# A change to a kernel

A Trainium2 kernel in raw Bass for eight cores. Each change is traced through the code before it is run; then its result is given, and at the end why.

## The reference

~~~python
import jax, jax.numpy as jnp
from jax import lax
import numpy as np
D_MODEL = 2048
BATCH = 16
SEQ = 2048
DEPTH = 2
D_MIX = D_MODEL
GROUP_DIM = 128
N_GROUPS = D_MIX // GROUP_DIM
MLA_WIDTH = D_MIX // 2
V_HEAD_DIM = 128
MLA_HEADS = MLA_WIDTH // V_HEAD_DIM
QK_NOPE_DIM = 128
QK_ROPE_DIM = 64
Q_LORA_RANK = 512
KV_LORA_RANK = 512
ROPE_THETA = 10000.0
Q_BLOCK = 128
CONF_WIDTH = D_MIX // 4
CONF_KERNEL = 31
SC_WIDTH = D_MIX - MLA_WIDTH - CONF_WIDTH
SC_KERNEL = 3
D_FF = 256 * ((8 * D_MODEL // 3 + 255) // 256)
IN_WIDTH = Q_LORA_RANK + KV_LORA_RANK + QK_ROPE_DIM + 2 * CONF_WIDTH + 3 * SC_WIDTH
RMS_EPS = 1e-6
LN_EPS = 1e-5
kernel_name = "hymba_mla_conformer_shortconv_macaron"
def rms_norm(x, g):
    xf = x.astype(jnp.float32)
    y = xf * lax.rsqrt(jnp.mean(xf * xf, axis=-1, keepdims=True) + RMS_EPS)
    return (y * g.astype(jnp.float32)).astype(x.dtype)
def layer_norm(x, g, b):
    xf = x.astype(jnp.float32)
    mu = jnp.mean(xf, axis=-1, keepdims=True)
    d = xf - mu
    var = jnp.mean(d * d, axis=-1, keepdims=True)
    return (d * lax.rsqrt(var + LN_EPS) * g.astype(jnp.float32) + b.astype(jnp.float32)).astype(x.dtype)
def swiglu(x, w_gate, w_up, w_down):
    return (jax.nn.silu(x @ w_gate) * (x @ w_up)) @ w_down
def causal_depthwise_conv(x, w):
    k, c = w.shape
    return lax.conv_general_dilated(
        x, w[:, None, :], window_strides=(1,), padding=[(k - 1, 0)],
        dimension_numbers=("NWC", "WIO", "NWC"), feature_group_count=c)
def rope_tables(seq):
    inv = 1.0 / (ROPE_THETA ** (jnp.arange(0, QK_ROPE_DIM, 2, dtype=jnp.float32) / QK_ROPE_DIM))
    ang = jnp.arange(seq, dtype=jnp.float32)[:, None] * inv[None, :]
    return jnp.cos(ang), jnp.sin(ang)
def apply_rope(x, cos, sin):
    xf = x.astype(jnp.float32)
    half = xf.shape[-1] // 2
    x1, x2 = xf[..., :half], xf[..., half:]
    return jnp.concatenate([x1 * cos - x2 * sin, x2 * cos + x1 * sin], axis=-1).astype(x.dtype)
def mla(c_q, c_kv, k_rope, q_norm, w_uq, kv_norm, w_ukv, cos, sin):
    b, s, _ = c_q.shape
    q = (rms_norm(c_q, q_norm) @ w_uq).reshape(b, s, MLA_HEADS, QK_NOPE_DIM + QK_ROPE_DIM)
    q_nope = q[..., :QK_NOPE_DIM]
    q_rope = apply_rope(q[..., QK_NOPE_DIM:], cos[:, None, :], sin[:, None, :])
    k_rope = apply_rope(k_rope, cos, sin)
    kv = (rms_norm(c_kv, kv_norm) @ w_ukv).reshape(b, s, MLA_HEADS, QK_NOPE_DIM + V_HEAD_DIM)
    k_nope, v = kv[..., :QK_NOPE_DIM], kv[..., QK_NOPE_DIM:]
    scale = (QK_NOPE_DIM + QK_ROPE_DIM) ** -0.5
    outs = []
    for i in range(s // Q_BLOCK):
        q0, q1 = i * Q_BLOCK, (i + 1) * Q_BLOCK
        sc = (jnp.einsum("bqhd,bkhd->bhqk", q_nope[:, q0:q1], k_nope[:, :q1])
              + jnp.einsum("bqhr,bkr->bhqk", q_rope[:, q0:q1], k_rope[:, :q1]))
        sc = sc.astype(jnp.float32) * scale
        qpos = q0 + jnp.arange(Q_BLOCK)[:, None]
        kpos = jnp.arange(q1)[None, :]
        sc = jnp.where(kpos <= qpos, sc, -jnp.inf)
        p = jax.nn.softmax(sc, axis=-1).astype(v.dtype)
        outs.append(jnp.einsum("bhqk,bkhd->bqhd", p, v[:, :q1]))
    o = jnp.concatenate(outs, axis=1)
    return o.reshape(b, s, MLA_HEADS * V_HEAD_DIM)
def conformer_conv(a, g, dw_w, dw_b, ln_g, ln_b):
    u = a * jax.nn.sigmoid(g)
    u = causal_depthwise_conv(u, dw_w) + dw_b
    u = layer_norm(u, ln_g, ln_b)
    return jax.nn.silu(u)
def short_conv(b_gate, c_gate, xs, w):
    return b_gate * causal_depthwise_conv(c_gate * xs, w)
def setup_inputs(seed: int = 0) -> dict:
    key = jax.random.key(seed)
    ks = jax.random.split(key, 24)
    f32 = jnp.float32
    L = DEPTH
    def w(k, shape, fan_in):
        return jax.random.normal(k, shape, f32) * (fan_in ** -0.5)
    def gain(k, shape):
        return 1.0 + 0.02 * jax.random.normal(k, shape, f32)
    def small(k, shape):
        return 0.02 * jax.random.normal(k, shape, f32)
    return {
        "x": jax.random.normal(ks[0], (BATCH, SEQ, D_MODEL), f32),
        "ffn1_norm": gain(ks[1], (L, D_MODEL)),
        "ffn1_w_gate": w(ks[2], (L, D_MODEL, D_FF), D_MODEL),
        "ffn1_w_up": w(ks[3], (L, D_MODEL, D_FF), D_MODEL),
        "ffn1_w_down": w(ks[4], (L, D_FF, D_MODEL), D_FF),
        "mix_norm": gain(ks[5], (L, D_MODEL)),
        "w_in": w(ks[6], (L, D_MODEL, IN_WIDTH), D_MODEL),
        "q_norm": gain(ks[7], (L, Q_LORA_RANK)),
        "w_uq": w(ks[8], (L, Q_LORA_RANK, MLA_HEADS * (QK_NOPE_DIM + QK_ROPE_DIM)), Q_LORA_RANK),
        "kv_norm": gain(ks[9], (L, KV_LORA_RANK)),
        "w_ukv": w(ks[10], (L, KV_LORA_RANK, MLA_HEADS * (QK_NOPE_DIM + V_HEAD_DIM)), KV_LORA_RANK),
        "conf_dw_w": w(ks[11], (L, CONF_KERNEL, CONF_WIDTH), CONF_KERNEL),
        "conf_dw_b": small(ks[12], (L, CONF_WIDTH)),
        "conf_ln_g": gain(ks[13], (L, CONF_WIDTH)),
        "conf_ln_b": small(ks[14], (L, CONF_WIDTH)),
        "sc_w": w(ks[15], (L, SC_KERNEL, SC_WIDTH), SC_KERNEL),
        "mix_out_norm": gain(ks[16], (L, N_GROUPS, GROUP_DIM)),
        "w_o": w(ks[17], (L, D_MIX, D_MODEL), D_MIX),
        "ffn2_norm": gain(ks[18], (L, D_MODEL)),
        "ffn2_w_gate": w(ks[19], (L, D_MODEL, D_FF), D_MODEL),
        "ffn2_w_up": w(ks[20], (L, D_MODEL, D_FF), D_MODEL),
        "ffn2_w_down": w(ks[21], (L, D_FF, D_MODEL), D_FF),
        "final_norm": gain(ks[22], (D_MODEL,)),
    }
def reference(x, ffn1_norm, ffn1_w_gate, ffn1_w_up, ffn1_w_down, mix_norm, w_in,
              q_norm, w_uq, kv_norm, w_ukv, conf_dw_w, conf_dw_b, conf_ln_g, conf_ln_b,
              sc_w, mix_out_norm, w_o, ffn2_norm, ffn2_w_gate, ffn2_w_up, ffn2_w_down,
              final_norm):
    b, s, _ = x.shape
    cos, sin = rope_tables(s)
    widths = [Q_LORA_RANK, KV_LORA_RANK, QK_ROPE_DIM, CONF_WIDTH, CONF_WIDTH, SC_WIDTH, SC_WIDTH, SC_WIDTH]
    split_at = [int(v) for v in np.cumsum(widths)[:-1]]
    h = x
    for l in range(DEPTH):
        h = h + 0.5 * swiglu(rms_norm(h, ffn1_norm[l]), ffn1_w_gate[l], ffn1_w_up[l], ffn1_w_down[l])
        z = rms_norm(h, mix_norm[l]) @ w_in[l]
        c_q, c_kv, k_rope, conf_a, conf_g, sc_b, sc_c, sc_x = jnp.split(z, split_at, axis=-1)
        o_mla = mla(c_q, c_kv, k_rope, q_norm[l], w_uq[l], kv_norm[l], w_ukv[l], cos, sin)
        o_conf = conformer_conv(conf_a, conf_g, conf_dw_w[l], conf_dw_b[l], conf_ln_g[l], conf_ln_b[l])
        o_sc = short_conv(sc_b, sc_c, sc_x, sc_w[l])
        y = jnp.concatenate([o_mla, o_conf, o_sc], axis=-1).reshape(b, s, N_GROUPS, GROUP_DIM)
        y = rms_norm(y, mix_out_norm[l]).reshape(b, s, D_MIX)
        h = h + y @ w_o[l]
        h = h + 0.5 * swiglu(rms_norm(h, ffn2_norm[l]), ffn2_w_gate[l], ffn2_w_up[l], ffn2_w_down[l])
    return rms_norm(h, final_norm)
~~~

## The kernel

This version passes the check below. Parts that the changes do not touch are left out, as marked.

~~~python
import numpy as np
from contextlib import ExitStack
import concourse.bass as bass
import concourse.mybir as mybir
from concourse.bass_utils import run_bass_kernel_spmd
F32 = mybir.dt.float32
BF16 = mybir.dt.bfloat16
ALU = mybir.AluOpType
AF = mybir.ActivationFunctionType
D = 2048
KC = 16
DFF = 5632
FC = 44
NPART = 4
FPP = 11
T = 512
H = 8
NS = 6
NH = 5
NHO = 2
RMS_EPS = 1e-6
# ... lines 22 to 28 stand in the diff
    'win': (29, 2048), 'uq': (8, 1024), 'ukv': (8, 1024), 'wo': (16, 2048),
    'g2': (44, 2048), 'u2': (44, 2048), 'd2': (64, 1408),
}
CAST_N = 4
class Sched:
# ... lines 34 to 42 left out
        self.res = {}
# ... lines 44 to 58 left out
    def _wait(self, eng, stamp):
        sem, key, val, peng = stamp
        if peng == eng:
            if eng == 'pe':
                return
        if val <= 0 or self.seen[eng].get(key, 0) >= val:
            return
        self.h[eng].wait_ge(sem, val)
        self.nwait += 1
        self.seen[eng][key] = val
    def _deps(self, eng, reads, writes):
        need = {}
        def add(stamp):
            k = stamp[1]
            if k not in need or need[k][2] < stamp[2]:
                need[k] = stamp
# ... lines 75 to 85 left out
        for s in need.values():
            self._wait(eng, s)
# ... lines 88 to 96 left out
    def _stamp(self, eng):
        return (self.sem[eng], self.semkey[eng], self.cnt[eng], eng)
    def op(self, eng, name, kw, reads=(), writes=()):
# ... lines 100 to 105 left out
    def mm(self, groups, reads=(), writes=()):
        self._deps('pe', reads, writes)
        ins = None
        for out, pairs, start, stop in groups:
            n = len(pairs)
            for i, (l, r) in enumerate(pairs):
                ins = self.nc.tensor.matmul(out, l, r, start=(start and i == 0), stop=(stop and i == n - 1))
                self.ninst += 1
        self.cnt['pe'] += 1
        ins.then_inc(self.sem['pe'], 1)
        self._commit(self._stamp('pe'), 'pe', reads, writes)
    def dma(self, q, out, in_, reads=(), writes=(), semname='d', serialize=True, commit=True):
        ds = self.dsem.get(semname)
        if ds is None:
            ds = [self._newsem(semname), 0]
            self.dsem[semname] = ds
        if serialize and ds[1] > 0:
            self._wait(q, (ds[0], semname, ds[1], 'dma'))
# ... lines 124 to 128 left out
        stamp = (ds[0], semname, ds[1], 'dma')
        if commit:
            self._commit(stamp, 'dma:' + semname, reads, writes)
        return stamp
    def wait_all_dma(self, eng):
        for name, ds in self.dsem.items():
            if ds[1] > 0:
                self._wait(eng, (ds[0], name, ds[1], 'dma'))
class Step:
    __slots__ = ('loads', 'fn', 'w', 'rel')
    def __init__(self, fn, loads=(), w=0.0, rel=None):
        self.loads = list(loads)
# ... lines 141 to 146 stand in the diff
    out = []
    acc = 0.0
# ... lines 149 to 157 left out
def build(nL, nS, S):
    nc = bass.Bass("TRN2", target_bir_lowering=False, dynamic_dma_scratch_size=8192)
    NT = S // T
    NKB = S // 128
    NV = nS * NT
    NPAR = nL * NPL + 16
    xT = nc.dram_tensor("xT", [NV * KC * 128, T], F32, kind="ExternalInput").ap()
    outT = nc.dram_tensor("outT", [NV * KC * 128, T], F32, kind="ExternalOutput").ap()
    hd = {'x': xT, 'out': outT}
# ... lines 167 to 173 stand in the diff
    wsrc, wdst = {}, {}
    for k, (nsl, W) in KINDS.items():
        wsrc[k] = nc.dram_tensor("w_" + k, [nL * nsl * 128, W], F32, kind="ExternalInput").ap()
        wdst[k] = nc.dram_tensor("b_" + k, [nL * nsl * 128, W], BF16, kind="Internal").ap()
    par_d = nc.dram_tensor("par", [128, NPAR], F32, kind="ExternalInput").ap()
    cst_d = nc.dram_tensor("cst", [128, S], F32, kind="ExternalInput").ap()
    msk_d = nc.dram_tensor("msk", [128, 128], F32, kind="ExternalInput").ap()
    dmat_d = nc.dram_tensor("dmat", [128, 128], F32, kind="ExternalInput").ap()
    with ExitStack() as stack:
        def sb(name, shape, dt):
# ... lines 184 to 190 stand in the diff
        ones = sb("ones", [128, 128], BF16)
        mask = sb("mask", [128, 128], BF16)
        dmat = sb("dmat_sb", [128, 128], F32)
        hin = sb("hin", [128, NH, T], F32)
        hout = sb("hout", [128, NHO, T], F32)
        accM = sb("accM", [128, T], F32)
        accS = sb("accS", [128, T], F32)
        sqt = sb("sqt", [128, 2, T], F32)
        lnt = sb("lnt", [128, T], F32)
        rsM = sb("rsM", [128, T], F32)
# ... lines 201 to 207 stand in the diff
        ubuf = sb("ubuf", [128, 4, T + 32], F32)
        uh = sb("uh", [128, 4, 32], F32)
        cacc = sb("cacc", [128, 4, T], F32)
        mbuf = sb("mbuf", [128, T + 4], F32)
# ... lines 212 to 218 stand in the diff
        krT = sb("krT", [128, S], BF16)
# ... lines 220 to 225 stand in the diff
        c32 = kvb[:, 0:4 * T].rearrange("p (a b) -> p a b", b=T)
        KVW = 4 * HS
# ... lines 228 to 231 left out
        def vkeys(i, a, b):
            return ovl((2 * i + 1) * HS + a // 2, (2 * i + 1) * HS + b // 2)
# ... lines 234 to 239 stand in the diff
            v = rot.get(name, 0)
            rot[name] = v + 1
            return v % n
# ... lines 243 to 249 left out
        def act(out, in_, func, reads, writes, **kw):
            sch.op('act', 'activation', dict(out=out, in_=in_, func=func, **kw), reads, writes)
        def tt(out, in0, in1, op, reads, writes, eng='dve'):
            sch.op(eng, 'tensor_tensor', dict(out=out, in0=in0, in1=in1, op=op), reads, writes)
        def stt(out, in0, scalar, in1, op0, op1, reads, writes):
            sch.op('dve', 'scalar_tensor_tensor',
                   dict(out=out, in0=in0, scalar=scalar, in1=in1, op0=op0, op1=op1), reads, writes)
# ... lines 257 to 260 left out
            sch.op('dve', 'tensor_scalar', kw, reads, writes)
# ... lines 262 to 267 stand in the diff
            nsl, W = KINDS[kind]
            si = nxt('slot', NS)
            r0 = (l * nsl + idx) * 128
# ... lines 271 to 306 stand in the diff
        def rstd_from(ps_ap, pkey, out_ap, okey, scale, eps):
            act(lnt[:, :], ps_ap, AF.Ln, [pkey], ['lnt'], scale=scale, bias=eps)
            act(out_ap, lnt[:, :], AF.Exp, ['lnt'], [okey], scale=-0.5)
        def fin2(bank, rs, rkey, i):
            sch.mm([(ps[:, bank, :], [(ones[:, :], smb[:, i, :])], True, True)],
# ... lines 312 to 321 stand in the diff
        class FFN:
            def __init__(self, which, l, s, t):
# ... lines 324 to 329 left out
                else:
# ... lines 331 to 336 stand in the diff
                if self.src == 'x':
                    for kc in range(KC):
                        st.append(Step(lambda i, kc=kc: sumsq(hin[:, i, :], ('hin', i), accP, 'accP', kc == 0),
                                       [('h', 'x', v, kc)]))
# ... lines 341 to 352 stand in the diff
                            [('hin', i), rk, 'par'], [('xnM', kc)])
# ... lines 354 to 360 left out
                    def g(sl, f=f, box=box):
                        b = bankM()
                        box['g'] = b
                        sch.mm([(ps[:, b, :], [(slots[:, sl, kc * 128:(kc + 1) * 128], xnM[:, kc, :])
                                               for kc in range(KC)], True, True)],
                               reads=[('slot', sl)] + xkM, writes=[('ps', b)])
                        gi = f % 2
                        act(sgt[:, gi, :], ps[:, b, :], AF.Tanh, [('ps', b)], [('sg', gi)], scale=0.5)
                        stt(sgt[:, gi, :], sgt[:, gi, :], 1.0, ps[:, b, :], ALU.add, ALU.mult,
                            [('ps', b), ('sg', gi)], [('sg', gi)])
                    def u(sl, f=f, box=box):
                        b = bankM()
                        sch.mm([(ps[:, b, :], [(slots[:, sl, kc * 128:(kc + 1) * 128], xnM[:, kc, :])
                                               for kc in range(KC)], True, True)],
                               reads=[('slot', sl)] + xkM, writes=[('ps', b)])
                        gi = f % 2
                        tt(actb[:, f, :], ps[:, b, :], sgt[:, gi, :], ALU.mult,
                           [('ps', b), ('sg', gi)], [('act', f)])
# ... lines 379 to 381 left out
            def dn(self):
                st = []
                gk, uk, dk = self.k
                for dc in range(KC):
                    box = {}
                    for q in range(NPART):
                        def d(sl, *hi, dc=dc, q=q, box=box):
# ... lines 389 to 391 left out
                            sch.mm([(ps[:, b, :], [(slots[:, sl, i * 128:(i + 1) * 128], actb[:, q * FPP + i, :])
                                                   for i in range(FPP)], q == 0, q == NPART - 1)],
                                   reads=[('slot', sl)] + [('act', q * FPP + i) for i in range(FPP)],
# ... lines 395 to 400 stand in the diff
                                sumsq(hout[:, o, :], ('hout', o), accM, 'accM', dc == 0)
                                hstore(self.dst, self.v, dc, o)
                        ld = [('w', dk, self.l, q * 16 + dc)]
# ... lines 404 to 407 left out
            def post(self):
# ... lines 409 to 415 stand in the diff
                    for kc in range(KC):
                        def f(i, kc=kc):
                            o = nxt('hout', NHO)
                            stt(hout[:, o, :], hin[:, i, :], pc(fcol + kc), rsP[:, :], ALU.mult, ALU.mult,
                                [('hin', i), 'rsP', 'par'], [('hout', o)])
# ... lines 421 to 429 stand in the diff
            sch.mm([(ps[:, 3, :], [(ones[:, :], sqb[:, i, :])], True, True)],
# ... lines 431 to 434 left out
        def mix_steps(l, s, t):
# ... lines 436 to 444 left out
            def add(fn, loads=(), n=0, rel=None):
                if n:
                    def g(*a):
                        fn(*a)
                        bg(n)
                    st.append(Step(g, loads, 0.0, rel))
# ... lines 451 to 457 stand in the diff
                    sch.op('dve', 'memset', dict(ap=mh[:, :, :], constant=0.0), [], [('mh', j) for j in range(4)])
            add(a0)
            for k2 in range(KC // 2):
                def f(i0, i1, k2=k2):
                    for i, kc in ((i0, 2 * k2), (i1, 2 * k2 + 1)):
                        stt(xnS[:, kc, :], hin[:, i, :], pc(base + 16 + kc), rsS[:, :], ALU.mult, ALU.mult,
                            [('hin', i), 'rsS', 'par'], [('xnS', kc)])
# ... lines 465 to 497 left out
                    def f(sl, j=j):
                        b = win(sl)
                        act(c32[:, j, :], ps[:, b, :], AF.Copy, [('ps', b)], ckeys(j))
                        act(lnb[:, j, :], ps[:, b, :], AF.Square, [('ps', b)], [('lnb', j)])
# ... lines 502 to 527 left out
            for j in range(4):
# ... lines 529 to 546 left out
                def fb(sl, j=j, box=box):
                    b = win(sl)
                    a2, a2k = box['a2']
                    tt(c32[:, j, :], ps[:, b, :], a2, ALU.mult, [('ps', b), a2k], ckeys(j))
# ... lines 551 to 560 stand in the diff
                    i = box['i']
                    sch.mm([(ps[:, 3, :], [(ones[:, :], sqb[:, i, :])], True, True)],
                           reads=[('sqb', i), 'ones'], writes=[('ps', 3)])
# ... lines 564 to 571 stand in the diff
            def proj(h):
                i = h % 2
                r0 = (par2 * H + h) * 128
# ... lines 575 to 584 stand in the diff
                    sch.mm([(ps[:, 3, :], [(slots[:, sl, kc * 256:kc * 256 + 128], cn[:, 0, kc, :]) for kc in range(4)],
# ... lines 586 to 593 left out
                def p2(sl):
                    box['s'] = sl
                    sch.mm([(ps[:, 3, :], [(slots[:, sl, kc * 256:kc * 256 + 128], cn[:, 1, kc, :]) for kc in range(4)],
# ... lines 597 to 603 stand in the diff
                    sch.mm([(ps[:, 3, tb * 128:(tb + 1) * 128],
                             [(cn[:, 1, kc, tb * 128:(tb + 1) * 128], slots[:, sl, kc * 256 + 128:kc * 256 + 256])
                              for kc in range(4)], True, True) for tb in range(4)],
# ... lines 607 to 613 stand in the diff
                add(p1, (), 2, rel=[lq])
# ... lines 615 to 637 left out
            def PV(ix):
# ... lines 639 to 643 left out
                sch.mm([(ps[:, 6, qlo:T], [(Vb[i][:, kb * 128:(kb + 1) * 128], P[:, pi, 0:N])], kb == 0, kb == NK - 1),
                        (ps[:, 7, qlo:T], [(ones[:, :], P[:, pi, 0:N])], kb == 0, kb == NK - 1)],
                       reads=[('p', pi), 'ones'] + vkeys(i, kb * 128, (kb + 1) * 128),
                       writes=[('ps', 6), ('ps', 7)])
            proj(0)
            proj(1)
            add(lambda: S_(0), (), 2)
            add(lambda: S_(1), (), 2)
            def ln_steps():
# ... lines 653 to 663 left out
                def c3():
# ... lines 665 to 671 left out
                    rstd_from(ta, tk, rsG, 'rsG', 1.0, LN_EPS)
# ... lines 673 to 680 stand in the diff
                        ts(cacc[:, j, :], cacc[:, j, :], pc(base + 184 + j), pc(base + 188 + j), ALU.mult, ALU.add,
# ... lines 682 to 684 left out
                        stt(cacc[:, j, :], ta, 1.0, cacc[:, j, :], ALU.add, ALU.mult, [tk, ('cacc', j)], [('cacc', j)])
# ... lines 686 to 695 stand in the diff
                box = {}
# ... lines 697 to 706 left out
                    group_norm_b(i, oa, ok, h, base + 204 + h)
# ... lines 708 to 716 stand in the diff
            for dc in range(KC):
                def fo(sl, i, dc=dc):
# ... lines 719 to 724 left out
                    hstore('b', v, dc, o)
# ... lines 726 to 732 stand in the diff
        sch.dma('pool', out=mask[:, :], in_=msk_d[:, :], writes=['mask'], semname='c1')
        sch.dma('pool', out=dmat[:, :], in_=dmat_d[:, :], writes=['dmat'], semname='c2')
        for l in range(nL):
            c0 = l * NPL + 56
            ts(par[:, c0:c0 + 124], par[:, c0:c0 + 124], 0.5, None, ALU.mult, None, ['par'], ['par'])
# ... lines 738 to 754 stand in the diff
            gu = F.gu()
# ... lines 756 to 759 left out
            dn = F.dn()
            pr = ffns[n + 1].prep() if n + 1 < len(ffns) else []
# ... lines 762 to 786 stand in the diff
                for i in range(n):
                    wready[(kind, l, i0 + i)] = st_
            return Step(f)
        def casts(kinds, l):
            ls = [[cast_step(k, l, i0) for i0 in range(0, KINDS[k][0], CAST_N)] for k in kinds]
            out = []
            for i in range(max(len(x) for x in ls)):
                for x in ls:
# ... lines 795 to 819 stand in the diff
            plan.append(s_)
            plan += after[i]
        seqW, seqH = [], []
        for si, s_ in enumerate(plan):
            for x in s_.loads:
                (seqW if x[0] == 'w' else seqH).append(x)
        st8 = dict(w=0, h=0, uw=0, uh=0)
        gotW, gotH = [], []
# ... lines 828 to 842 stand in the diff
                    assert iw < len(gotW), x
# ... lines 844 to 870 left out
def prep_shared(inp, nL, S):
# ... lines 872 to 890 left out
    NPAR = nL * NPL + 16
    par = np.zeros((128, NPAR), np.float32)
# ... lines 893 to 922 left out
def run(inputs, nL, n_cores, nS, S, core_ids=None, trace=False):
# ... lines 924 to 931 left out
        xs = x[c * nS:(c + 1) * nS]
# ... lines 933 to 936 left out
    res = run_bass_kernel_spmd(nc, in_maps, core_ids=(core_ids or list(range(n_cores))), trace=trace)
# ... lines 938 to 944 left out
    out, _ = run(inputs, nL=2, n_cores=8, nS=2, S=2048)
    return out
~~~

## The check

Each version is built for the chip and then run in the instruction-level simulator with its race detector on. The run must end, and the outputs must be finite and agree with the reference within bounds. A version can fail by a data race, a semaphore race, a deadlock, NaN or inf, wrong values, a read of memory that it has not written, or a refusal by the build. The simulator fills memory that was never written with NaN and refuses most reads of bytes that still belong to an earlier tile.

## Change 1, to the kernel above

~~~diff
--- before.py
+++ after.py
@@ -22,7 +22,7 @@
 LN_EPS = 1e-5
 SCALE = float(192 ** -0.5)
 NPL = 220
-LAG = 4
+LAG = 6
 MM = 0.216
 KINDS = {
     'g1': (44, 2048), 'u1': (44, 2048), 'd1': (64, 1408),
@@ -141,6 +141,15 @@
         self.fn = fn
         self.w = w
         self.rel = [x for x in self.loads if x[0] == 'w'] if rel is None else rel
+def bisect(xs, x):
+    lo, hi = 0, len(xs)
+    while lo < hi:
+        m = (lo + hi) // 2
+        if xs[m] <= x:
+            lo = m + 1
+        else:
+            hi = m
+    return max(0, lo - 2)
 def spread(base, extra, lo=0.0, hi=1.0):
     n = len(extra)
     tot = sum(s.w for s in base)
@@ -167,7 +176,7 @@
     for n in ('a', 'b', 'c'):
         hd[n] = nc.dram_tensor("h" + n, [NV * KC * 128, T], F32, kind="Internal").ap()
     rsd = {}
-    for n in ('a', 'c'):
+    for n in ('a', 'b', 'c'):
         rsd[n] = nc.dram_tensor("rs" + n, [NV * 128, T], F32, kind="Internal").ap()
     kscr = nc.dram_tensor("kscr", [2 * H * 128, S], BF16, kind="Internal").ap()
     vscr = nc.dram_tensor("vscr", [2 * H * 128, S], BF16, kind="Internal").ap()
@@ -184,7 +193,7 @@
             return stack.enter_context(nc.sbuf_tensor(name, shape, dt))
         xnM = sb("xnM", [128, KC, T], BF16)
         xnS = sb("xnS", [128, KC, T], BF16)
-        actb = sb("actb", [128, FC, T], BF16)
+        actf = sb("actf", [128, FC * T // 2], F32)
         sgt = sb("sgt", [128, 2, T], F32)
         slots = sb("slots", [128, NS, 2048], BF16)
         par = sb("par_sb", [128, NPAR], F32)
@@ -201,7 +210,6 @@
         rsS = sb("rsS", [128, T], F32)
         smb = sb("smb", [128, 3, T], BF16)
         accP = sb("accP", [128, T], F32)
-        rsW = sb("rsW", [128, T], F32)
         rsP = sb("rsP", [128, T], F32)
         rsGt = sb("rsG", [128, T], F32)
         cs = sb("cs_sb", [128, T], F32)
@@ -212,7 +220,7 @@
         mh = sb("mh", [128, 4, 2], F32)
         cn = sb("cn", [128, 2, 4, T], BF16)
         lnb = sb("lnb", [128, 4, T], BF16)
-        sqb = sb("sqb", [128, 2, T], BF16)
+        sqb = sb("sqb", [128, 3, T], BF16)
         qT = sb("qT", [128, 2, T], BF16)
         qrT = sb("qrT", [128, 2, T], BF16)
         kvb = sb("kvb", [128, 4 * S // 2], F32)
@@ -220,6 +228,7 @@
         P = sb("P", [128, 3, T], BF16)
         tmpt = sb("tmpt", [128, 4, T], F32)
         ps = stack.enter_context(nc.psum_tensor("ps", [128, 8, 512], F32))
+        actb = actf[:, :].bitcast(BF16).rearrange("p (f t) -> p f t", t=T)
         HS = S // 2
         Kb = [kvb[:, (2 * i) * HS:(2 * i + 1) * HS].bitcast(BF16) for i in range(2)]
         Vb = [kvb[:, (2 * i + 1) * HS:(2 * i + 2) * HS].bitcast(BF16) for i in range(2)]
@@ -234,6 +243,18 @@
         def ckeys(j):
             return ovl(j * T, (j + 1) * T)
         yT = xnS
+        big = [(kvb[:, i * T:(i + 1) * T], [('kv', 2 * i), ('kv', 2 * i + 1)]) for i in range(4 * HS // T)]
+        big += [(cacc[:, j, :], [('cacc', j)]) for j in range(4)]
+        big += [(tmpt[:, j, :], [('tmp', j)]) for j in range(4)]
+        big += [(ubuf[:, j, 0:T], [('ub', j)]) for j in range(4)]
+        act2 = []
+        for ap, ks in big:
+            hb = ap.bitcast(BF16)
+            act2.append((hb[:, 0:T], ks[0]))
+            act2.append((hb[:, T:2 * T], ks[-1]))
+        act2 += [(cn[:, a, j, :], ('cn', a, j)) for a in range(2) for j in range(4)]
+        act2 += [(krT[:, i * T:(i + 1) * T], ('kr', i)) for i in range(S // T)]
+        act2 += [(qT[:, i, :], ('q', i)) for i in range(2)] + [(qrT[:, i, :], ('qr', i)) for i in range(2)]
         sch = Sched(nc, stack)
         rot = {}
         def nxt(name, n):
@@ -262,6 +283,8 @@
         def pc(c):
             return par[:, c:c + 1]
         wready = {}
+        wbq = []
+        pes = []
         produced = set()
         staged = set()
         def wload(kind, l, idx):
@@ -271,36 +294,43 @@
             if (kind, l, idx) in staged:
                 sch.dma('pool', out=slots[:, si, 0:W], in_=wsrc[kind][r0:r0 + 128, :],
                         writes=[('slot', si)], semname="sslot%d" % si)
-                wready[(kind, l, idx)] = sch.dma(
-                    'sp', out=wdst[kind][r0:r0 + 128, :], in_=slots[:, si, 0:W],
-                    reads=[('slot', si)], semname="wb%d" % (si % 3))
                 staged.discard((kind, l, idx))
+                def wb():
+                    wready[(kind, l, idx)] = sch.dma(
+                        'sp', out=wdst[kind][r0:r0 + 128, :], in_=slots[:, si, 0:W],
+                        reads=[('slot', si)], semname="wb%d" % (si % 3))
+                wbq.append(wb)
+                if len(wbq) > 3:
+                    wbq.pop(0)()
             else:
+                while wbq:
+                    wbq.pop(0)()
                 sch._wait('sp', wready[(kind, l, idx)])
                 sch.dma('sp', out=slots[:, si, 0:W], in_=wdst[kind][r0:r0 + 128, :],
                         writes=[('slot', si)], semname="slot%d" % si)
             return si
         def wok(kind, l, idx):
-            return (kind, l, idx) in staged or (kind, l, idx) in wready
+            return (kind, l, idx) in staged or (kind, l, idx) in wready or len(wbq) > 0
         def hload(buf, v, kc):
             i = nxt('hin', NH)
             r0 = (v * KC + kc) * 128
-            sch.dma('sp', out=hin[:, i, :], in_=hd[buf][r0:r0 + 128, :],
+            sch.dma('pool', out=hin[:, i, :], in_=hd[buf][r0:r0 + 128, :],
                     reads=[('hd', buf, v, kc)], writes=[('hin', i)], semname="hin%d" % i)
             return i
         def hok(buf, v, kc):
             return buf == 'x' or (buf, v, kc) in produced
         def hstore(buf, v, kc, i):
             r0 = (v * KC + kc) * 128
-            sch.dma('sp', out=hd[buf][r0:r0 + 128, :], in_=hout[:, i, :],
+            sch.dma('pool', out=hd[buf][r0:r0 + 128, :], in_=hout[:, i, :],
                     reads=[('hout', i)], writes=[('hd', buf, v, kc)], semname="hout%d" % i)
             produced.add((buf, v, kc))
         def sumsq(src, skey, acc, akey, first):
+            sk = skey if isinstance(skey, list) else [skey]
             if first:
-                act(acc[:, :], src, AF.Square, [skey], [akey])
+                act(acc[:, :], src, AF.Square, sk, [akey])
             else:
                 i = nxt('sqt', 2)
-                act(sqt[:, i, :], src, AF.Square, [skey], [('sqt', i)])
+                act(sqt[:, i, :], src, AF.Square, sk, [('sqt', i)])
                 tt(acc[:, :], acc[:, :], sqt[:, i, :], ALU.add, [akey, ('sqt', i)], [akey])
         def fin1(acc, akey, i):
             act(smb[:, i, :], acc[:, :], AF.Copy, [akey], [('smb', i)])
@@ -312,10 +342,11 @@
                    reads=[('smb', i), 'ones'], writes=[('ps', bank)])
             rstd_from(ps[:, bank, :], ('ps', bank), rs[:, :], rkey, 1.0 / D, RMS_EPS)
         def rs_store(buf, v, rs, rkey):
-            sch.dma('sp', out=rsd[buf][v * 128:(v + 1) * 128, :], in_=rs[:, :],
+            sch.dma('pool', out=rsd[buf][v * 128:(v + 1) * 128, :], in_=rs[:, :],
                     reads=[rkey], writes=[('rsd', buf, v)], semname="rst_" + buf)
         def rs_load(buf, v, rs, rkey):
-            sch.dma('sp', out=rs[:, :], in_=rsd[buf][v * 128:(v + 1) * 128, :],
+            assert ('rsd', buf, v) in sch.res, (buf, v)
+            sch.dma('pool', out=rs[:, :], in_=rsd[buf][v * 128:(v + 1) * 128, :],
                     reads=[('rsd', buf, v)], writes=[rkey], semname="rld_" + str(rkey))
         xkM = [('xnM', kc) for kc in range(KC)]
         xkS = [('xnS', kc) for kc in range(KC)]
@@ -331,6 +362,7 @@
                     self.src, self.dst = 'b', 'c'
                 self.gcol = l * NPL + (0 if which == 1 else 32)
                 self.last = which == 2 and l == nL - 1
+                self.final = self.last and self.v == NV - 1
             def prep(self):
                 st = []
                 v = self.v
@@ -341,12 +373,10 @@
                     st.append(Step(lambda: fin1(accP, 'accP', 0)))
                     st.append(Step(lambda: None))
                     st.append(Step(lambda: fin2(bankM(), rsM, 'rsM', 0)))
-                elif self.src == 'c':
-                    st.append(Step(lambda: rs_load('c', v, rsM, 'rsM')))
+                else:
+                    st.append(Step(lambda: rs_load(self.src, v, rsM, 'rsM')))
                     st.append(Step(lambda: None))
-                else:
-                    st.append(Step(lambda: None))
-                rs, rk = (rsM, 'rsM') if self.which == 1 else (rsW, 'rsW')
+                rs, rk = rsM, 'rsM'
                 for kc in range(KC):
                     def f(i, kc=kc):
                         stt(xnM[:, kc, :], hin[:, i, :], pc(self.gcol + kc), rs[:, :], ALU.mult, ALU.mult,
@@ -395,6 +425,12 @@
                                    writes=[('ps', b)])
                             if q == NPART - 1:
                                 i = hi[0]
+                                if self.final:
+                                    ba, bk = big[dc]
+                                    stt(ba, ps[:, b, :], 0.25, hin[:, i, :], ALU.mult, ALU.add,
+                                        [('ps', b), ('hin', i)], bk)
+                                    sumsq(ba, bk, accM, 'accM', dc == 0)
+                                    return
                                 o = nxt('hout', NHO)
                                 stt(hout[:, o, :], ps[:, b, :], 0.25, hin[:, i, :], ALU.mult, ALU.add,
                                     [('ps', b), ('hin', i)], [('hout', o)])
@@ -409,7 +445,16 @@
                 st = [Step(lambda: fin1(accM, 'accM', 1))]
                 st.append(Step(lambda: None))
                 st.append(Step(lambda: fin2(bankM(), rsP, 'rsP', 1)))
-                if not self.last:
+                if self.final:
+                    fcol = nL * NPL
+                    for kc in range(KC):
+                        def f(kc=kc):
+                            ba, bk = big[kc]
+                            stt(ba, ba, pc(fcol + kc), rsP[:, :], ALU.mult, ALU.mult, bk + ['rsP', 'par'], bk)
+                            r0 = (self.v * KC + kc) * 128
+                            sch.dma('sp', out=outT[r0:r0 + 128, :], in_=ba, reads=bk, semname="fin%d" % (kc % 8))
+                        st.append(Step(f))
+                elif not self.last:
                     st.append(Step(lambda: rs_store(self.dst, self.v, rsP, 'rsP')))
                 else:
                     fcol = nL * NPL
@@ -421,9 +466,121 @@
                             hstore('out', self.v, kc, o)
                         st.append(Step(f, [('h', self.dst, self.v, kc)]))
                 return st
+        class Joint:
+            last = False
+            def __init__(self, l, va, vb, first):
+                self.l, self.v, self.first = l, (va, vb), first
+                self.gcol = l * NPL
+            def prep(self):
+                st = []
+                XN = ((xnM, 'xnM'), (xnS, 'xnS'))
+                for z in range(2):
+                    v = self.v[z]
+                    if self.first:
+                        def ld(z=z, v=v):
+                            for kc in range(KC):
+                                r0 = (v * KC + kc) * 128
+                                a, k = self.xbuf(z, kc)
+                                sch.dma('sp', out=a, in_=xT[r0:r0 + 128, :], writes=k, semname="x%d" % (kc % 8))
+                        st.append(Step(ld))
+                for z in range(2):
+                    v = self.v[z]
+                    for kc in range(KC):
+                        if self.first:
+                            def f(kc=kc, z=z):
+                                a, k = self.xbuf(z, kc)
+                                sumsq(a, k, accP, 'accP', kc == 0)
+                            st.append(Step(f))
+                        else:
+                            st.append(Step(lambda i, kc=kc: sumsq(hin[:, i, :], ('hin', i), accP, 'accP', kc == 0),
+                                           [('h', 'x', v, kc)]))
+                    st.append(Step(lambda: fin1(accP, 'accP', 0)))
+                    if not self.first:
+                        st.append(Step(lambda: None))
+                    st.append(Step(lambda: fin2(3, rsM, 'rsM', 0)))
+                    xn, xk = XN[z]
+                    for kc in range(KC):
+                        if self.first:
+                            def f(kc=kc, z=z, xn=xn, xk=xk):
+                                a, k = self.xbuf(z, kc)
+                                stt(xn[:, kc, :], a, pc(self.gcol + kc), rsM[:, :], ALU.mult, ALU.mult,
+                                    k + ['rsM', 'par'], [(xk, kc)])
+                            st.append(Step(f))
+                        else:
+                            def f(i, kc=kc, xn=xn, xk=xk):
+                                stt(xn[:, kc, :], hin[:, i, :], pc(self.gcol + kc), rsM[:, :], ALU.mult, ALU.mult,
+                                    [('hin', i), 'rsM', 'par'], [(xk, kc)])
+                            st.append(Step(f, [('h', 'x', v, kc)]))
+                return st
+            def xbuf(self, z, kc):
+                if z == 0:
+                    return actf[:, kc * T:(kc + 1) * T], [('act', 2 * kc), ('act', 2 * kc + 1)]
+                return big[kc]
+            def ab(self, z, f):
+                if z == 0:
+                    return actb[:, f, :], ('act', f)
+                return act2[f]
+            def gu(self):
+                st = []
+                XN = ((xnM, xkM), (xnS, xkS))
+                for f in range(FC):
+                    def g(sl, f=f):
+                        for z in range(2):
+                            xn, xk = XN[z]
+                            b = nxt('J', 8)
+                            sch.mm([(ps[:, b, :], [(slots[:, sl, kc * 128:(kc + 1) * 128], xn[:, kc, :])
+                                                   for kc in range(KC)], True, True)],
+                                   reads=[('slot', sl)] + xk, writes=[('ps', b)])
+                            act(sgt[:, z, :], ps[:, b, :], AF.Tanh, [('ps', b)], [('sg', z)], scale=0.5)
+                            stt(sgt[:, z, :], sgt[:, z, :], 1.0, ps[:, b, :], ALU.add, ALU.mult,
+                                [('ps', b), ('sg', z)], [('sg', z)])
+                    def u(sl, f=f):
+                        for z in range(2):
+                            xn, xk = XN[z]
+                            b = nxt('J', 8)
+                            sch.mm([(ps[:, b, :], [(slots[:, sl, kc * 128:(kc + 1) * 128], xn[:, kc, :])
+                                                   for kc in range(KC)], True, True)],
+                                   reads=[('slot', sl)] + xk, writes=[('ps', b)])
+                            a, k = self.ab(z, f)
+                            tt(a, ps[:, b, :], sgt[:, z, :], ALU.mult, [('ps', b), ('sg', z)], [k])
+                    st.append(Step(g, [('w', 'g1', self.l, f)], 32 * MM))
+                    st.append(Step(u, [('w', 'u1', self.l, f)], 32 * MM))
+                return st
+            def dn(self):
+                st = []
+                for dc in range(KC):
+                    bb = (4 + 2 * (dc % 2), 5 + 2 * (dc % 2))
+                    for q in range(NPART):
+                        def d(sl, *hi, dc=dc, q=q, bb=bb):
+                            for z in range(2):
+                                b = bb[z]
+                                ks = [self.ab(z, q * FPP + i) for i in range(FPP)]
+                                sch.mm([(ps[:, b, :], [(slots[:, sl, i * 128:(i + 1) * 128], ks[i][0])
+                                                       for i in range(FPP)], q == 0, q == NPART - 1)],
+                                       reads=[('slot', sl)] + [k for _, k in ks], writes=[('ps', b)])
+                                if q == NPART - 1:
+                                    i = hi[z]
+                                    o = nxt('hout', NHO)
+                                    stt(hout[:, o, :], ps[:, b, :], 0.25, hin[:, i, :], ALU.mult, ALU.add,
+                                        [('ps', b), ('hin', i)], [('hout', o)])
+                                    sumsq(hout[:, o, :], ('hout', o), (accM, accS)[z], ('accM', 'accS')[z], dc == 0)
+                                    hstore('a', self.v[z], dc, o)
+                        ld = [('w', 'd1', self.l, q * 16 + dc)]
+                        if q == NPART - 1:
+                            ld += [('h', 'x', self.v[0], dc), ('h', 'x', self.v[1], dc)]
+                        st.append(Step(d, ld, 2 * FPP * MM))
+                return st
+            def post(self):
+                st = []
+                for z in range(2):
+                    st.append(Step(lambda z=z: fin1((accM, accS)[z], ('accM', 'accS')[z], 1 + z)))
+                for z in range(2):
+                    st.append(Step(lambda z=z: fin2(3, rsP, 'rsP', 1 + z)))
+                    st.append(Step(lambda z=z: rs_store('a', self.v[z], rsP, 'rsP')))
+                return st
         rsG = rsGt[:, :]
         def group_norm_a(src, skey):
-            i = nxt('sqb', 2)
+            i = nxt('sqb', 3)
             act(sqb[:, i, :], src, AF.Square, [skey], [('sqb', i)])
             return i
         def group_norm_b(i, src, skey, yc, gcol, eps=RMS_EPS):
@@ -451,7 +608,7 @@
                 else:
                     st.append(Step(fn, loads, 0.0, rel))
             def a0():
-                sch.dma('sp', out=cs[:, :], in_=cst_d[:, g0:g0 + T], writes=['cs'], semname='tab')
+                sch.dma('pool', out=cs[:, :], in_=cst_d[:, g0:g0 + T], writes=['cs'], semname='tab')
                 rs_load('a', v, rsS, 'rsS')
                 if t == 0:
                     sch.op('dve', 'memset', dict(ap=uh[:, :, :], constant=0.0), [], [('uh', j) for j in range(4)])
@@ -551,10 +708,11 @@
                 add(fc, [('w', 'win', l, 17 + j)], 2)
                 add(fx, [('w', 'win', l, 21 + j)], 2)
                 add(fb, [('w', 'win', l, 25 + j)], 2)
+            gas, gbs = [], []
             for j in range(4):
                 box = {}
                 def ga(j=j, box=box):
-                    i = nxt('sqb', 2)
+                    i = nxt('sqb', 3)
                     act(sqb[:, i, :], c32[:, j, :], AF.Square, ckeys(j), [('sqb', i)])
                     box['i'] = i
                 def gb(j=j, box=box):
@@ -564,8 +722,10 @@
                     rstd_from(ps[:, 3, :], ('ps', 3), rsG, 'rsG', 1.0 / 128, RMS_EPS)
                     stt(yT[:, 12 + j, :], c32[:, j, :], pc(base + 204 + 12 + j), rsG, ALU.mult, ALU.mult,
                         ckeys(j) + ['rsG', 'par'], [('xnS', 12 + j)])
-                add(ga, (), 2)
-                add(gb, (), 2)
+                gas.append(ga)
+                gbs.append(gb)
+            for x in (gas[0], gas[1], gbs[0], gas[2], gbs[1], gas[3], gbs[2], gbs[3]):
+                add(x, (), 2)
             NK = 4 * t + 4
             cqk = [('cn', 0, kc) for kc in range(4)]
             ckk = [('cn', 1, kc) for kc in range(4)]
@@ -575,10 +735,10 @@
                 box = {}
                 def p0(sl):
                     if t > 0:
-                        sch.dma('sp', out=Kb[i][:, 0:g0], in_=kscr[r0:r0 + 128, 0:g0],
+                        sch.dma('pool', out=Kb[i][:, 0:g0], in_=kscr[r0:r0 + 128, 0:g0],
                                 reads=[('kd', par2, h, x) for x in range(t)], writes=kkeys(i, 0, g0),
                                 semname="kl%d" % i)
-                        sch.dma('sp', out=Vb[i][:, 0:g0], in_=vscr[r0:r0 + 128, 0:g0],
+                        sch.dma('pool', out=Vb[i][:, 0:g0], in_=vscr[r0:r0 + 128, 0:g0],
                                 reads=[('vd', par2, h, x) for x in range(t)], writes=vkeys(i, 0, g0),
                                 semname="vl%d" % i)
                     box['s'] = sl
@@ -597,7 +757,7 @@
                              True, True)], reads=[('slot', sl)] + ckk, writes=[('ps', 3)])
                     act(Kb[i][:, g0:g0 + T], ps[:, 3, :], AF.Copy, [('ps', 3)], kkeys(i, g0, g0 + T))
                     if t < NT - 1:
-                        sch.dma('sp', out=kscr[r0:r0 + 128, g0:g0 + T], in_=Kb[i][:, g0:g0 + T],
+                        sch.dma('pool', out=kscr[r0:r0 + 128, g0:g0 + T], in_=Kb[i][:, g0:g0 + T],
                                 reads=kkeys(i, g0, g0 + T), writes=[('kd', par2, h, t)], semname="ks%d" % i)
                 def p3():
                     sl = box['s']
@@ -607,7 +767,7 @@
                            reads=[('slot', sl)] + ckk, writes=[('ps', 3)])
                     act(Vb[i][:, g0:g0 + T], ps[:, 3, :], AF.Copy, [('ps', 3)], vkeys(i, g0, g0 + T))
                     if t < NT - 1:
-                        sch.dma('sp', out=vscr[r0:r0 + 128, g0:g0 + T], in_=Vb[i][:, g0:g0 + T],
+                        sch.dma('pool', out=vscr[r0:r0 + 128, g0:g0 + T], in_=Vb[i][:, g0:g0 + T],
                                 reads=vkeys(i, g0, g0 + T), writes=[('vd', par2, h, t)], semname="vs%d" % i)
                 lq, lkv = ('w', 'uq', l, h), ('w', 'ukv', l, h)
                 add(p0, [lq], 2, rel=[])
@@ -673,8 +833,11 @@
                     for j in range(4):
                         tt(cacc[:, j, :], cacc[:, j, :], rsG, ALU.mult, [('cacc', j), 'rsG'], [('cacc', j)])
                 add(c0)
+                add(lambda: None)
                 add(c1)
+                add(lambda: None)
                 add(c3)
+                c4s, c5s = [], []
                 for j in range(4):
                     box = {}
                     def c4(j=j, box=box):
@@ -686,10 +849,15 @@
                         box['i'] = group_norm_a(cacc[:, j, :], ('cacc', j))
                     def c5(j=j, box=box):
                         group_norm_b(box['i'], cacc[:, j, :], ('cacc', j), 8 + j, base + 204 + 8 + j, 4.0 * RMS_EPS)
-                    add(c4)
-                    add(c5)
+                    c4s.append(c4)
+                    c5s.append(c5)
+                for x in (c4s[0], c4s[1], None, c5s[0], c4s[2], c5s[1], c4s[3], c5s[2], None, c5s[3]):
+                    add(x if x else (lambda: None))
+            late = []
             for ix in range(len(flat)):
                 h, kb = flat[ix]
+                if kb == 3 and late:
+                    add(late.pop(0), (), 2)
                 if kb < NK - 1:
                     add(lambda ix=ix: (PV(ix), S_(ix + 2)), (), 2)
                     continue
@@ -708,9 +876,13 @@
                 add(fl, (), 2)
                 if h + 2 < H:
                     proj(h + 2)
+                    add(fgn)
+                elif h < H - 1:
+                    late.append(fgn)
                 else:
                     add(lambda: None)
-                add(fgn)
+                    add(lambda: None)
+                    add(fgn)
                 if h == 4:
                     ln_steps()
             ykeys = xkS
@@ -726,7 +898,8 @@
                 add(fo, [('w', 'wo', l, dc), ('h', 'a', v, dc)])
             add(lambda: fin1(accS, 'accS', 2))
             add(lambda: None)
-            add(lambda: fin2(3, rsW, 'rsW', 2))
+            add(lambda: fin2(3, rsS, 'rsS', 2))
+            add(lambda: rs_store('b', v, rsS, 'rsS'))
             return st
         sch.op('dve', 'memset', dict(ap=ones[:, :], constant=1.0), [], ['ones'])
         sch.dma('pool', out=par[:, :], in_=par_d[:, :], writes=['par'], semname='c0')
@@ -738,17 +911,18 @@
         units = [(l, s, t) for l in range(nL) for s in range(nS) for t in range(NT)]
         N = len(units)
         lag = min(LAG, NV - 2)
-        order = [(1, u) for u in range(lag)]
+        npair = 2 if lag >= 4 else 1
+        order = [('J', p) for p in range(npair)] + [(1, u) for u in range(2 * npair, lag)]
         for u in range(N):
             if u + lag < N:
                 order.append((1, u + lag))
             order.append((2, u))
-        ffns = [FFN(w, *units[u]) for w, u in order]
+        ffns = [Joint(0, 2 * u, 2 * u + 1, u == 0) if w == 'J' else FFN(w, *units[u]) for w, u in order]
         for k in ('g1', 'u1', 'd1'):
             for idx in range(KINDS[k][0]):
                 staged.add((k, 0, idx))
         M = list(ffns[0].prep())
-        start, dns, end = {}, {}, {}
+        start, dns, end, prv = {}, {}, {}, {}
         post = []
         for n, F in enumerate(ffns):
             start[order[n]] = len(M)
@@ -762,25 +936,27 @@
             M += spread(dn, pr, 0.08, 0.92)
             end[order[n]] = len(M)
             post = F.post()
+            if n:
+                prv[order[n]] = order[n - 1]
         M += post
+        for p in range(npair):
+            for u in (2 * p, 2 * p + 1):
+                start[(1, u)], end[(1, u)] = start[('J', p)], end[('J', p)]
         cum = [0.0]
         for s_ in M:
             cum.append(cum[-1] + s_.w)
         after = [[] for _ in M]
-        def place(steps, lo, hi):
-            a, b = cum[lo], cum[hi]
+        def at(x):
+            return bisect(cum, x)
+        def place(steps, a, b):
             n = len(steps)
-            p = lo
             for j, s_ in enumerate(steps):
-                x = a + (b - a) * (j + 0.5) / n
-                while p < hi - 1 and cum[p + 1] < x:
-                    p += 1
-                after[p].append(s_)
+                after[min(len(M) - 1, at(a + (b - a) * (j + 0.5) / n))].append(s_)
         def cast_step(kind, l, i0):
             nsl, W = KINDS[kind]
             n = min(CAST_N, nsl - i0)
             def f():
-                sch._wait('pool', sch._stamp('pe'))
+                sch._wait('pool', pes[max(0, len(pes) - 14)])
                 r0 = (l * nsl + i0) * 128
                 st_ = sch.dma('pool', out=wdst[kind][r0:r0 + n * 128, :], in_=wsrc[kind][r0:r0 + n * 128, :],
                               semname="cast%d" % nxt('cast', 7), commit=False)
@@ -795,25 +971,31 @@
                     if i < len(x):
                         out.append(x[i])
             return out
-        wend = {}
-        wst = {}
+        UW = (2 * FC * KC + NPART * KC * FPP) * MM
+        a0 = cum[end[('J', npair - 1)]] + 30.0
+        z0 = cum[dns[(2, N - 2)]] - 4.0
+        lo = a0
+        wst, wnd = {}, {}
         for u in range(N):
-            prv = (1, u + lag) if u + lag < N else (2, u - 1)
-            wend[u] = dns[prv]
-            wst[u] = max(wend[u - 1] if u else dns[(1, lag - 1)], end[(1, u)] + 4)
+            lo = max(lo, cum[end[(1, u)]] + 30.0)
+            hi = min(a0 + (z0 - a0) * (u + 1) / N, cum[dns[prv[(2, u)]]] - 4.0)
+            wst[u], wnd[u] = lo, hi
+            assert hi - lo > 0.4 * UW, (u, lo, hi)
+            lo = hi
         mixk = lambda l: casts(('win',), l) + casts(('uq', 'ukv'), l) + casts(('wo',), l)
         f2k = lambda l: casts(('g2', 'u2'), l) + casts(('d2',), l)
-        place(mixk(0), end[(1, 0)], wst[0] if wst[0] > end[(1, 0)] + 40 else wst[0])
-        place(f2k(0), start[(1, min(2, lag - 1))], start[(2, 0)])
+        place(mixk(0), 0.2 * a0, 0.6 * a0)
+        place(f2k(0), 0.55 * a0, cum[start[(2, 0)]] - 0.5 * UW)
         for l in range(1, nL):
             u0 = l * NV
-            place(casts(('g1', 'u1'), l) + casts(('d1',), l), start[(2, u0 - NV)], start[(1, u0)] - 70)
-            place(mixk(l), start[(1, u0)] - 60, wst[u0] - 40)
-            place(f2k(l), start[(1, u0)], start[(2, u0)] - 40)
+            place(casts(('g1', 'u1'), l) + casts(('d1',), l), cum[start[(2, u0 - NV)]] - 0.7 * UW,
+                  cum[start[(1, u0)]] - 0.5 * UW)
+            place(mixk(l), cum[start[(1, u0)]] - 0.5 * UW, wst[u0] - 0.5 * UW)
+            place(f2k(l), cum[start[(1, u0)]], cum[start[(2, u0)]] - 0.5 * UW)
         for u in range(N):
-            place(mix_steps(*units[u]), wst[u], wend[u])
+            place(mix_steps(*units[u]), wst[u], wnd[u])
         plan = []
-        marks = set(v_ for k_, v_ in enumerate(sorted(start.values())) if k_ % 6 == 0)
+        marks = set(v_ for k_, v_ in enumerate(sorted(set(start.values()))) if k_ % 6 == 0)
         for i, s_ in enumerate(M):
             if i in marks:
                 plan.append(Step(sch.new_epoch))
@@ -828,15 +1010,16 @@
         pos = {id(x): n for n, x in enumerate(seqW)}
         freed = [False] * len(seqW)
         def pump():
+            while st8['h'] < len(seqH) and st8['h'] - st8['uh'] < NH and hok(*seqH[st8['h']][1:]):
+                gotH.append(hload(*seqH[st8['h']][1:]))
+                st8['h'] += 1
             while st8['w'] < len(seqW) and st8['w'] - st8['uw'] < NS and wok(*seqW[st8['w']][1:]):
                 gotW.append(wload(*seqW[st8['w']][1:]))
                 st8['w'] += 1
-            while st8['h'] < len(seqH) and st8['h'] - st8['uh'] < NH and hok(*seqH[st8['h']][1:]):
-                gotH.append(hload(*seqH[st8['h']][1:]))
-                st8['h'] += 1
         iw = ih = 0
         for s_ in plan:
             pump()
+            pes.append(sch._stamp('pe'))
             args = []
             for x in s_.loads:
                 if x[0] == 'w':
~~~

### Trace

1. The diff, in order.
 - `LAG` 4 to 6; `bisect` added. `rsd` gains 'b'. `actb` becomes a BF16 view of `actf`. `rsW` removed (2048 B per partition), `sqb` 2 to 3 rows (+1024 B).
 - `big`/`act2` alias kvb, cacc, tmpt, ubuf, cn, krT, qT and qrT.
 - `wload` defers write-backs in `wbq`; `wok` widened. h, rs, K/V scratch and cs DMAs move from sp to pool.
 - The second FFN takes its rstd through DRAM `rsd['b']` into rsM. A `final` path writes `big[dc]` and stores from there.
 - `Joint` handles two tiles per weight load: xnM/xnS, banks `nxt('J', 8)`, 3 and 4..7.
 - Group norms are staggered; `late` holds head 6's norm.
 - Order, placement, cast waits (`pes`) and pump order are rewritten.

2. Space and views. `actf` has 44*512/2 = 11264 floats = 45056 B, the same as 44*512 BF16. Net SBUF falls by 1024 B. `big` has 4*1024/512 = 8 kvb pieces plus 4+4+4 = 20. `act2` has 40 halves, then 8 `cn` rows, so f = 0..43 ends at `cn[:, 0, 3, :]`. krT and qT are never reached. Closed.

3. Do the aliases carry the owners' keys? `('cacc', j)`, `('cn', 0, kc)` and `ckeys` through `ovl` appear in use. The body of `ovl` and the uses of ubuf, with its key, and tmpt's key are left out. `big` takes two 'kv' keys per 512 floats, which implies 256-float units. Nothing printed contradicts it. Mixer work also starts 30 us after the last Joint, so these keys matter mainly at that boundary and at `final`.

4. Deferred write-back. Staged load n pushes `wb`; at length 4 the oldest is issued, so a write-back trails by at most 3 loads. Slots rotate by 6, so slot si is reused at load n+6, after `wb(n)` has recorded its read. Could the loose `wok` reach `wready[...]` with a missing key? All 44+44+64 = 152 staged loads belong to J0, since J1's prep spread in J0's dn has only h loads. The next weight is J1's `('g1', 0, 0)`, written back long before. Its else branch does `while wbq: wbq.pop(0)()`. From then on `wbq` is empty and `wok` is strict. Closed.

5. J0 prep. z=0 loads go to `actf[:, kc*T:(kc+1)*T]` with keys act 2kc and 2kc+1; kc=15 covers rows 30 and 31. z=1 goes to `big[0..15]`. Every `stt` to xnM/xnS is emitted before gu. The first gu write, `actb[:, 0, :]`, carries `('act', 0)`. The semaphores `x0..x7` are used four times each, each reuse after the serialize wait. Nothing unwritten is read.

6. Joint gu. Step g fills `sgt[:, z, :]` for both z and u reads both. Each matmul group starts and stops inside one call, and its bank is read in that step. Post's `fin2(3, ...)` falls between steps, so it meets no open group.

7. Joint dn. dc=0 accumulates in banks 4 and 5, dc=1 in 6 and 7, dc=2 in 4 and 5 again. Groups stay open across q=0..3 while J1's prep calls `fin2(3, rsM, ...)`. Bank 3 is another bank; the Trainium skill's PSUM page says that a first matmul clears only its own bank's bits, so the partial sums survive. FFN (1,4)'s prep uses `bankM()`, whose body is left out; the mixer's printed banks 3, 6 and 7 suggest that it stays below 3. J1's prep overwrites xnM/xnS during J0's dn, which reads only act rows.

8. hin capacity. The q=3 step takes two h loads and `NH` is 5, so both fit once earlier ones are released. `(accM, accS)[z]` and smb rows 1 and 2 stay separate from accP and row 0. rsP is refilled after `rs_store`; the recorded read orders this.

9. Schedule. NV = 8, N = 16, lag = 6, UW = 2112*0.216 = 456 us. The order is J0 (0-2 UW), J1 (2-4), (1,4), (1,5), (1,6) at 6, (2,0) at 7, (1,7), (2,1) at 9, (1,8) at 10. (1,15) is at 24, (2,8) at 23, (2,15) at 31. a0 is 4.07 UW and z0 30.66 UW, so each mixer gets about 1.66 UW, above the asserted 0.4. hi0 = 5.73, below 6.66. hi14 is about 29.0, below 29.66. hi15 = 30.66. `bisect` returns one step early, so mixer steps stay before the reader's dn.

10. Layer reuse of DRAM. (1,8) needs 'c' of v=0 from (2,0), done at 8; its prep lies at 9.67. (1,8) rewrites 'a' near 10.7, after mixer 0 ended at 5.73. Mixer 8 rewrites 'b' from 17.4, after (2,0). (1,15) rewrites 'a' of v=7 at 24.7, after mixer 7 ended at 17.4. Could a stale `produced` entry let a prefetch fetch layer 0's 'b'? The lookahead is 5 h loads. At wo step 12 it can reach prep kc=0 or 1, stored 11 or more steps before. Closed.

11. rstd of 'b'. `fin2(3, rsS, ...)` then `rs_store('b', ...)` end the mixer before the previous dn. Prep's `rs_load('b')` follows inside it, with a key wait. The next mixer's `rs_load('a')` into rsS waits for the store's read. In layer 1 the assertion alone could accept an old entry, but the order in step 9 puts the new store first.

12. Casts. Mixer weights of layer 0 are placed at 0.2..0.6 a0 and first needed past a0. g2/u2/d2 finish by 6.5 UW, needed at 7. Layer 1's g1/u1/d1 run 6.3..9.5, needed at 10; its mixer weights 9.5..16.9, needed at 17.4. `pes` holds earlier stamps only, and is non-empty because it is appended before the step's function runs. Stamps carry their semaphore and key; the epoch code is left out, but resource stamps also outlive an epoch.

13. Queue moves. The Trainium skill states that DMAs on one queue are not ordered by it and that the full completion count is what counts. Each moved DMA still goes through `_deps`, and `peng` is 'dma', so `_wait` never skips it as same-engine. Names such as `hin%d`, `rld_`, `ks%d` move wholly to pool; fp32 and BF16 plain copies are legal there. Every wait refers to an instruction emitted earlier, so no cycle can form, the deferred `wb` included.

14. Rotation of `sqb`. The order ga0, ga1, gb0, ga2, gb1, ga3, gb2, gb3 uses rows 0, 1, 2, 0; row 0 returns after gb0. The c4/c5 order is the same. Head 6's norm is popped at kb=3 of head 7; at t=0 that is the last block, still before fl of head 7. No projection and no other `sqb` allocation lies between. The home of `oa` is left out.

15. Final tile. (2,15) begins its dn after mixer 15 ended at 30.66 UW, so kvb, cacc and tmpt are free. dc=0..15 write `big[dc]`; post scales in place after rsP and stores with `reads=bk`. Its `self.v` is 7 and no 'c' reload is made. The end-of-kernel call to `wait_all_dma` is unprinted, but that function covers every name, `fin0..7` included.

16. Weighing. No printed line yields a fault. The riskiest new access is the second tile's activations in the mixer's buffers; `act2.append((hb[:, 0:T], ks[0]))` with the owners' keys, and `a0 = cum[end[('J', npair - 1)]] + 30.0`, close it. The remaining doubt is the unprinted key names. The forecast is a pass.

Verdict before the run: it passes the check (chance of passing: 83 in 100).

### Result

The version passed the check. It also gave the right result on a Trainium2 chip.

## Why change 1 passed

A near version gave wrong values:

~~~text
output 0 (16, 2048, 2048): relative error 2.056e-01 (under 2e-2 is asked for); farthest at (0, 1133, 1369): 0.7800161838531494 for -1.283796787261963
~~~

From that version to this one:

~~~diff
--- before.py
+++ after.py
@@ -346,4 +346,5 @@
                     reads=[rkey], writes=[('rsd', buf, v)], semname="rst_" + buf)
         def rs_load(buf, v, rs, rkey):
+            assert ('rsd', buf, v) in sch.res, (buf, v)
             sch.dma('pool', out=rs[:, :], in_=rsd[buf][v * 128:(v + 1) * 128, :],
                     reads=[('rsd', buf, v)], writes=[rkey], semname="rld_" + str(rkey))
@@ -724,5 +725,5 @@
                 gas.append(ga)
                 gbs.append(gb)
-            for x in (gas[0], gas[1], gbs[0], gas[2], gbs[1], gas[3], gbs[2]):
+            for x in (gas[0], gas[1], gbs[0], gas[2], gbs[1], gas[3], gbs[2], gbs[3]):
                 add(x, (), 2)
             NK = 4 * t + 4
@@ -806,5 +807,4 @@
                        writes=[('ps', 6), ('ps', 7)])
             proj(0)
-            add(gbs[3], (), 2)
             proj(1)
             add(lambda: S_(0), (), 2)
@@ -973,10 +973,10 @@
             return out
         UW = (2 * FC * KC + NPART * KC * FPP) * MM
-        a0 = cum[end[('J', npair - 1)]] + 2.0
+        a0 = cum[end[('J', npair - 1)]] + 30.0
         z0 = cum[dns[(2, N - 2)]] - 4.0
         lo = a0
         wst, wnd = {}, {}
         for u in range(N):
-            lo = max(lo, cum[end[(1, u)]] + 8.0)
+            lo = max(lo, cum[end[(1, u)]] + 30.0)
             hi = min(a0 + (z0 - a0) * (u + 1) / N, cum[dns[prv[(2, u)]]] - 4.0)
             wst[u], wnd[u] = lo, hi
~~~

The easy break is the overlay of the short-conv result on head 0's keys and values. `c32 = kvb[:, 0:4 * T]` is floats 0 to 2047. With S = 2048, `HS` is 1024, so `Kb[0]` is floats 0 to 1023 and `Vb[0]` is 1024 to 2047. `c32[:, 3, :]` is floats 1536 to 2047, that is `Vb[0]` columns 1024 to 2047.

`gb` reads `c32[:, j, :]` for its final scaling, so every `gb` must be emitted before `proj(0)`. The tuple ending in `gbs[2], gbs[3]` does that. `Sched` orders accesses in the order they are emitted, so it keeps a wrong emission order race-free too.

The near version emitted `gbs[3]` after `proj(0)`. At t = 0 and t = 1 the V writes reach only columns 0 to 1023, so row 3 survives. At t = 2, p3 writes columns 1024 to 1535, floats 1536 to 1791; at t = 3 the load and p3 cover the whole row. The first 256 columns of `yT[:, 15, :]` at t = 2, and all 512 at t = 3, then hold V data times a valid rstd and the gain: finite and wrong. The message's farthest element, position 1133, lies in the part overwritten at t = 2 (positions 1024 to 1279). The other differing lines do not make this fault: the assertion changes no value, and the offsets 2.0 and 8.0 still place every mixer after the last `dn` step of the last Joint. That the moved `gbs[3]` alone gives 2.056e-01 is likely, but it was not run by itself. The deciding rule comes from the code.

The trace in hindsight. The forecast was right. Step 14 came closest: it quoted the order ending in gb3, but tested only the `sqb` rows and never asked when `proj(0)` overwrites `c32`, so the real risk stayed unclosed. Step 9's schedule, recounted, holds: UW = 2112 * 0.216 = 456 us, hi0 = 5.73 UW, hi15 = 30.66 UW. Steps 3 (`ovl`, ubuf and tmpt keys), 7 (`bankM` below 3), 12 (epoch code), 14 (home of `oa`) and 15 (the closing `wait_all_dma` call) rested on left-out lines. The pass, in the simulator and on the chip, shows that none of these doubts broke this run.

To carry over. When norm steps are staggered or deferred, check the last read of each aliased buffer against the first step that reuses its bytes, for every tile index: tracking by emission order keeps a wrong order race-free and silently wrong.
